# A change to a kernel

A Trainium2 kernel in raw Bass. Each change is traced through the code before it is run; then its result is given, and at the end why.

## The inputs

From the reference program:

~~~python
D_MODEL = 1024
BATCH = 1
SEQ = 256
DEPTH = 2
HEAD_DIM = 64
N_HEADS_A = 4
N_HEADS_B = 6
N_HEADS_C = 6
WIDTH_A = N_HEADS_A * HEAD_DIM
WIDTH_B = N_HEADS_B * HEAD_DIM
WIDTH_C = N_HEADS_C * HEAD_DIM
MIX_WIDTH = WIDTH_A + WIDTH_B + WIDTH_C
DIFF_DIM = HEAD_DIM // 2
ROPE_THETA = 500000.0
ROPE_FRACTION = 4
Q_BLOCK = 128
DILATED_CONFIGS = ((128, 1), (512, 4), (2048, 16))
SW_BLOCK = 64
GRID_W = 64
NA_ROWS_MAX = 8
NA_COLS = 16
D_FF_DENSE = 2816
N_EXPERTS = 8
TOP_K = 2
D_FF_EXPERT = 3584
N_DENSE = (DEPTH + 1) // 2
N_MOE = DEPTH // 2
DEEPNORM_ALPHA = (2 * DEPTH) ** 0.25
DEEPNORM_BETA = (8 * DEPTH) ** -0.25
LN_EPS = 1e-5
NEG = -1e30
kernel_name = 'hybrid_diff_dilated_natten_moe_encoder'
_drawn_inputs = setup_inputs
def setup_inputs(seed: int = 0) -> dict:
    key = jax.random.key(seed)
    ks = jax.random.split(key, 18)
    D = D_MODEL
    f32 = jnp.float32
    def nrm(k, shape, scale):
        return jax.random.normal(k, shape, f32) * scale
    col_scale = np.ones(3 * MIX_WIDTH, np.float32)
    off = 0
    for w in (WIDTH_A, WIDTH_B, WIDTH_C):
        col_scale[off + 2 * w: off + 3 * w] = DEEPNORM_BETA
        off += 3 * w
    return {
        'x': nrm(ks[0], (BATCH, SEQ, D), 1.0),
        'w_in': nrm(ks[1], (DEPTH, D, 3 * MIX_WIDTH), D ** -0.5) * jnp.asarray(col_scale),
        'w_out': nrm(ks[2], (DEPTH, MIX_WIDTH, D), MIX_WIDTH ** -0.5 * DEEPNORM_BETA),
        'beta_mix': 1.0 + nrm(ks[3], (DEPTH, MIX_WIDTH), 0.02),
        'diff_lambda': nrm(ks[4], (DEPTH, 4, DIFF_DIM), 0.1),
        'diff_norm_g': 1.0 + nrm(ks[5], (DEPTH, HEAD_DIM), 0.02),
        'na_rpb': nrm(ks[6], (DEPTH, N_HEADS_C, 2 * NA_ROWS_MAX - 1, 2 * NA_COLS - 1), 0.02),
        'ln1_g': 1.0 + nrm(ks[7], (DEPTH, D), 0.02),
        'ln1_b': nrm(ks[8], (DEPTH, D), 0.02),
        'ln2_g': 1.0 + nrm(ks[9], (DEPTH, D), 0.02),
        'ln2_b': nrm(ks[10], (DEPTH, D), 0.02),
        'ffn_w_gate': nrm(ks[11], (N_DENSE, D, D_FF_DENSE), D ** -0.5),
        'ffn_w_up': nrm(ks[12], (N_DENSE, D, D_FF_DENSE), D ** -0.5),
        'ffn_w_down': nrm(ks[13], (N_DENSE, D_FF_DENSE, D), D_FF_DENSE ** -0.5 * DEEPNORM_BETA),
        'moe_w_router': nrm(ks[14], (N_MOE, D, N_EXPERTS), D ** -0.5),
        'moe_w_gate': nrm(ks[15], (N_MOE, N_EXPERTS, D, D_FF_EXPERT), D ** -0.5),
        'moe_w_up': nrm(ks[16], (N_MOE, N_EXPERTS, D, D_FF_EXPERT), D ** -0.5),
        'moe_w_down': nrm(ks[17], (N_MOE, N_EXPERTS, D_FF_EXPERT, D), D_FF_EXPERT ** -0.5 * DEEPNORM_BETA),
    }
def setup_inputs(seed=0):
    import zlib
    import numpy as np
    out = dict(_drawn_inputs(seed))
    spreads = {}
    factors = {'beta_mix': 7.239, 'diff_lambda': 3.895, 'diff_norm_g': 8.0, 'na_rpb': 64.0}
    for name, (base, spread) in spreads.items():
        noise = np.random.default_rng([zlib.crc32(name.encode()), seed]).standard_normal(out[name].shape)
        drawn = base * np.exp(spread * noise) if base else spread * noise
        out[name] = __import__('jax').numpy.asarray(drawn.astype(out[name].dtype))
    for name, factor in factors.items():
        out[name] = (out[name] * factor).astype(out[name].dtype)
    return out
~~~

## The kernel

This version passes the check below. Parts that the changes do not touch are left out, as marked.

~~~python
from contextlib import ExitStack
import math
import numpy as np
import concourse.bass as bass
from concourse import mybir
P = 128
D = 1024
SEQ = 256
NT = SEQ // P
KT = D // P
DEPTH = 2
HD = 64
HA, HB, HC = 4, 6, 6
WA, WB, WC = HA * HD, HB * HD, HC * HD
# ... lines 15 to 18 left out
F_DENSE, F_EXP, NE = 2816, 3584, 8
# ... lines 20 to 23 left out
SMALL = P // 4
MAX_LARGE = min(NE, TOP * SEQ // (SMALL + 1))
CW = 512
# ... lines 27 to 43 left out
U_IN = 2 * IN_CHUNKS
U_OUT = D // 256
FFN_W = [CW] * (F_DENSE // CW) + [F_DENSE % CW]
U_FFN_COL = [2] * (F_DENSE // CW) + [1]
U_FFN = 2 * sum(U_FFN_COL) + F_DENSE // 256
BASE_IN = [0, U_IN + U_OUT + U_FFN]
BASE_OUT = [b + U_IN for b in BASE_IN]
# ... lines 51 to 91 left out
assert TOP * SEQ > NE * SMALL, "one expert at least is large, so that the first is"
# ... lines 93 to 109 left out
for _name, _w in (("ident", P), ("iota", P), ("before", P), ("ones", P), ("lower", NE * NE),
# ... lines 111 to 115 left out
def shape_table():
# ... lines 117 to 121 left out
    put("ident", np.eye(P))
# ... lines 123 to 147 left out
def encoder(nc, x, w_in, w_out, beta_mix, diff_lambda, diff_norm_g, na_rpb, ln1_g, ln1_b, ln2_g, ln2_b,
            ffn_w_gate, ffn_w_up, ffn_w_down, moe_w_router, moe_w_gate, moe_w_up, moe_w_down, table, out):
    ctx = ExitStack()
    with ctx:
# ... lines 152 to 159 left out
        xT_hi = sb("xT_hi", [P, KT, SEQ], F32R)
        xT_lo = sb("xT_lo", [P, KT, SEQ], F32R)
# ... lines 162 to 166 left out
        router_parts = sb("router_parts", [P, KT, 2 * NE], F32R)
# ... lines 168 to 176 left out
        with ExitStack() as s:
            proj = sb("proj", [P, NT, QKV], scope=s)
            qk_hi = sb("qk_hi", [P, 2 * KT, SEQ], F32R, scope=s)
            qk_lo = sb("qk_lo", [P, 2 * KT, SEQ], F32R, scope=s)
# ... lines 181 to 189 left out
            router = sb("router", [P, KT, NE], scope=s)
# ... lines 191 to 201 left out
        with ExitStack() as s:
            hT_hi = sb("hT_hi", [P, F_EXP // P, SEQ], F32R, scope=s)
            hT_lo = sb("hT_lo", [P, F_EXP // P, SEQ], F32R, scope=s)
            xs = sb("xs", [P, KT, SMALL], scope=s)
# ... lines 206 to 233 left out
        bank = ctx.enter_context(nc.psum_tensor("bank", [P, 8, CW], F32))
        rpb_dram = nc.dram_tensor("rpb_scratch", [DEPTH, 2, HC, 6, P], F32)
# ... lines 236 to 241 left out
        ident = const("ident")
# ... lines 243 to 247 left out
        hi_done = sem("hi_done")
# ... lines 249 to 252 left out
        t_hi = sem("t_hi")
        t_lo = sem("t_lo")
# ... lines 255 to 357 left out
            GROUPS += [(seg, kind, qt, pair) for pair in pairs]
        NG = len(GROUPS)
        SEG_END = [max(i for i, g in enumerate(GROUPS) if g[0] == seg) + 1 for seg in range(len(SEGMENTS))]
        NSEG = len(SEGMENTS)
        SUM_AT = {"a": 0, "b": 8, "c": 14}
        def prob_matrices(kind):
            return 1 if kind == "a" else 2
        def sum_column(kind, heads, i):
            return SUM_AT[kind] + (2 * heads[0] + i if kind == "a" else heads[i])
        SLOT_AT = {(4, 1): 0, (5, 0): 1, (5, 1): 2, (6, 0): 3, (6, 1): 4, (7, 0): 5, (7, 1): 6, (8, 0): 7,
                   (9, 0): 8, (9, 1): 9, (10, 0): 10, (10, 1): 11, (11, 0): 12, (11, 1): 13}
        SCORES_AT = {(3, 1): 0, (4, 0): 1, (4, 1): 2, (5, 0): 3, (5, 1): 4, (6, 0): 5, (6, 1): 6, (7, 0): 7,
                     (8, 0): 8, (8, 1): 9, (9, 0): 10, (9, 1): 11, (10, 0): 12, (10, 1): 13, (11, 0): 14, (11, 1): 15}
        EXPS_AT = {((2 * u + tt + 1) // 2, (tt + 1) % 2): a for (u, tt), a in SCORES_AT.items()}
        VALUES_AT = {(5, 0): 0, (5, 1): 1, (6, 0): 2, (6, 1): 3, (7, 0): 4, (7, 1): 5, (8, 0): 6, (8, 1): 7,
                     (9, 1): 8, (10, 0): 9, (10, 1): 10, (11, 0): 11, (11, 1): 12}
        QK_BEFORE = {(2, 1): (0, 1), (9, 1): (5,), (10, 0): (6,)}
        QK_BEHIND = {(7, 1): (2, 3), (8, 0): (4,), (11, 1): (7,)}
        QK_BANK = [2, 3, 0, 1, 2, 6, 7, 6]
        MERGED_IN = {(10, 1): 0, (11, 1): 1}
        MIXED_BANKS = (7, 6, 0, 1)
        FFN_BANKS = (2, 3, 0, 1)
        GATE, UP = 2, 0
        N_MERGED = 5
        def qk_tiles(k):
            if k < 2:
                return [(j, k) for j in range(4)]
            base, r = (4, k - 2) if k < 5 else (10, k - 5)
            if r < 2:
                return [(base + 3 * a + b, r) for a in range(2) for b in range(2)]
            return [(base + 3 * a + 2, tt) for a in range(2) for tt in range(NT)]
        def qk_part(t, k):
            if k < 2:
                return t[:, 0:4, k * P:(k + 1) * P]
            base, r = (4, k - 2) if k < 5 else (10, k - 5)
            v = t[:, base:base + 6, :].rearrange("p (a b) t -> p a b t", b=3)
            return v[:, :, 0:2, r * P:(r + 1) * P] if r < 2 else v[:, :, 2, :]
        def qk_psum_part(k):
            v = bank[:, QK_BANK[k], :]
            if k < 2:
                return v.rearrange("p (k t) -> p k t", t=P)
            if k in (4, 7):
                return v.rearrange("p (a t) -> p a t", a=2)
# ... lines 401 to 415 left out
        def _(sp):
            def load_tokens(tt):
                sp.dma_start(xtok[:, tt, :], x[0, tt * P:(tt + 1) * P, :]).then_inc(x_in[tt], 16)
            def load(n, src, free=None, first=True):
# ... lines 420 to 423 left out
                k = src.shape[1]
                to = raw[:, n % NR, :].rearrange("p (k n) -> p k n", k=k)
                if n in (BASE_IN[0], BASE_MOE) and first:
                    sp.dma_start(to[:, 0:k // 2, :], src[:, 0:k // 2, :]).then_inc(first_in, 16)
                    sp.dma_start(to[:, k // 2:, :], src[:, k // 2:, :]).then_inc(raw_in[n % NR], 16)
                else:
                    sp.dma_start(to, src).then_inc(raw_in[n % NR], 16)
# ... lines 431 to 436 left out
            for l in range(DEPTH):
                for u in range(U_IN):
# ... lines 439 to 442 left out
                    load(BASE_IN[l] + u, columns(w_in[l], u // 2, u % 2, 2, CW))
# ... lines 444 to 452 left out
            def expert_block(n, e, kind, c, part, free=None, first=False):
                if kind == "down":
                    src = moe_w_down[0, bass.ds(e, 1), c * 256:(c + 1) * 256, :]
                else:
                    w = moe_w_gate if kind == "gate" else moe_w_up
                    k = D // 2
                    src = w[0, bass.ds(e, 1), part * k:(part + 1) * k, c * CW:(c + 1) * CW]
                load(n, src.rearrange("o (k p) n -> p (o k) n", p=P), free, first)
            def expert_loads(units, order, e_large, e_small, off, off_l, again=None):
# ... lines 462 to 472 left out
                for j, u in enumerate(order):
                    who, i, kind, c, part = units[u]
                    if (who, i) not in experts:
                        at = sp.snap(e_large + i if who == "L" else e_small + i)
                        experts[who, i] = sp.value_load(work[0:1, bass.ds(at, 1)], min_val=0, max_val=NE - 1)
                        if j == 0:
                            first_at = at
# ... lines 480 to 517 left out
        def _(pool):
# ... lines 519 to 537 left out
            def toeplitz(l):
                pool.wait_ge(scratch_in, 32 * (l + 1))
                for rl in range(2):
                    src = bass.AP(tensor=rpb_dram, offset=(l * 2 + rl) * HC * 6 * P,
                                  ap=[[1, GRID_W], [P, HC * 6], [1, GRID_W]])
                    pool.dma_start(shifted[rl * GRID_W:(rl + 1) * GRID_W], src).then_inc(toeplitz_in, 16)
# ... lines 544 to 560 left out
            for l in range(DEPTH):
# ... lines 562 to 568 left out
                if l == 0:
                    pool.wait_ge(unit_used, BASE_IN[0] + 6)
                pool.dma_start(row[:], beta_mix[l:l + 1, :].broadcast_to([P, D])).then_inc(beta_in, 16)
                if l == 0:
                    pool.wait_ge(unit_used, BASE_IN[0] + 9)
# ... lines 574 to 583 left out
        @block.scalar
        def _(act):
            act.dma_start(tab[:, 0:P], table[:, 0:P]).then_inc(ident_in, 16)
            def split_hi(n):
                act.wait_ge(raw_in[n % NR], 16 * (n // NR + 1))
                if n >= NH:
                    act.wait_ge(unit_used, n - NH + 1)
                nc.scalar.activation(w_hi[:, n % NH, :], raw[:, n % NR, :], ACT.Copy).then_inc(hi_done, 1)
            HALVES = (slice(0, UNIT // 2), slice(UNIT // 2, UNIT))
            def first_split_hi(n, times):
                act.wait_ge(first_in, 16 * times)
                nc.scalar.activation(w_hi[:, n % NH, HALVES[0]], raw[:, n % NR, HALVES[0]], ACT.Copy).then_inc(first_hi, 1)
                act.wait_ge(raw_in[n % NR], 16 * (n // NR + 1))
                nc.scalar.activation(w_hi[:, n % NH, HALVES[1]], raw[:, n % NR, HALVES[1]], ACT.Copy).then_inc(hi_done, 1)
            def static_split(n):
                if n < BASE_MOE:
                    split_hi(n)
            def transposed(rnd, tt):
                for half in range(2):
                    g = 2 * tt + half
                    act.wait_ge(t_psum, 4 * rnd + g + 1)
                    nc.scalar.activation(xT_hi[:, 4 * half:4 * half + 4, tt * P:(tt + 1) * P],
                                         bank[:, FFN_BANKS[g], :].rearrange("p (k t) -> p k t", t=P), ACT.Copy).then_inc(t_hi, 1)
            def qk_group(l, k):
                act.wait_ge(qk_psum, 8 * l + k + 1)
                nc.scalar.activation(qk_part(qk_hi, k), qk_psum_part(k), ACT.Copy).then_inc(qk_hi_in, 1)
            def merged_group(l, m):
                act.wait_ge(m_psum, N_MERGED * l + m + 1)
                nc.scalar.activation(merged_part(qk_hi, m), merged_psum_part(m), ACT.Copy).then_inc(m_hi, 1)
            def proj_copy(l, u, tt):
                j = u // 2
                if tt == 0:
                    act.wait_ge(proj_psum, l * IN_CHUNKS + j + 1)
                else:
                    act.wait_ge(unit_used, BASE_IN[l] + u + 1)
                nc.scalar.activation(proj[:, tt, j * CW:(j + 1) * CW], bank[:, 6 + tt, :],
                                     ACT.Copy).then_inc(proj_in, 1)
            def exps(l, a):
                seg, kind, qt, heads = GROUPS[a]
                ga = l * NG + a
                act.wait_ge(max_done, ga + 1)
                if ga >= 2:
                    act.wait_ge(p_psum, ga - 1)
                for i in range(2):
                    at = sum_column(kind, heads, i)
                    src = bank[:, 2 * (ga % 2) + i, 0:SEQ] if kind == "a" else score[:, ga % 2, i, :]
                    ins = nc.scalar.activation(prob[:, ga % 2, i, :], src, ACT.Exp,
                                               bias=neg_max[:, ga % 4, i:i + 1],
                                               scale=DIFF ** -0.5 if kind == "a" else 1.0,
                                               accum_out=sums[:, qt, at:at + 1])
                ins.then_inc(exp_done, 1)
            def prob_copy(l, a):
# ... lines 636 to 640 left out
                nc.scalar.activation(probT[:, ga % 2, 0:n, :], bank[:, 4, 0:n * P].rearrange("p (n q) -> p n q", q=P),
                                     ACT.Copy).then_inc(p_in, 1)
# ... lines 643 to 646 left out
            def hidden_hi(c, w, cb, tts, off_c=0):
                act.wait_ge(h_psum, cb + c + 1 + off_c)
                for tt in tts:
                    n = w[c] // P
                    b = 4 + tt if len(tts) > 1 else 4 + c % 2
                    ins = nc.scalar.activation(hT_hi[:, 4 * c:4 * c + n, tt * P:(tt + 1) * P],
                                               bank[:, b, 0:w[c]].rearrange("p (k t) -> p k t", t=P), ACT.Copy)
# ... lines 654 to 672 left out
            for l in range(DEPTH):
# ... lines 674 to 680 left out
                for u in range(U_IN):
                    for tt in range(NT):
# ... lines 683 to 697 left out
                        if (u, tt) == (1, 1):
                            static_split(BASE_IN[l] + NH)
                        if 0 < u < U_IN - 1 and tt == 1:
                            static_split(BASE_IN[l] + u + NH)
# ... lines 702 to 732 left out
            def large_split(at, load, o, off, use):
                n, m = BASE_MOE + load[at[o]], BASE_MOE + o
                if o == 0 and at is LARGE_AT["trio"]:
# ... lines 736 to 741 left out
                if o >= NH:
                    act.wait_ge(unit_used, BASE_MOE + at[o - NH] + 1 + off)
                elif at is LARGE_AT["trio"]:
# ... lines 745 to 747 left out
                nc.scalar.activation(w_hi[:, m % NH, :], raw[:, n % NR, :], ACT.Copy).then_inc(hi_done, 1)
            def gathered(item):
                act.wait_ge(gather_psum, item + 1)
                nc.scalar.activation(xs[:], bank[:, 5, 0:KT * SMALL].rearrange("p (k j) -> p k j", j=SMALL),
                                     ACT.Copy).then_inc(g_in, 1)
            def small_half(c, kind, cs, used):
# ... lines 754 to 758 left out
                nc.scalar.activation(hid_s[P // 2:P, c % 2, :], bank[P // 2:P, 6 if kind == "gate" else 7, :],
                                     ACT.Copy).then_inc(s_half, 1)
# ... lines 761 to 763 left out
            def small_hidden(c, cs):
                act.wait_ge(s_psum, cs + (c + 1))
                nc.scalar.activation(hs[:, 4 * c:4 * c + 4, :],
                                     bank[:, 5, 0:4 * SMALL].rearrange("p (k j) -> p k j", j=SMALL),
                                     ACT.Copy).then_inc(s_in, 1)
# ... lines 769 to 774 left out
            def large_hidden_hi(c, tt, eb):
                act.wait_ge(e_psum, eb + (2 * c + tt + 1))
                nc.scalar.activation(hT_hi[:, 4 * c:4 * c + 4, tt * P:(tt + 1) * P],
                                     bank[:, 4, :].rearrange("p (k t) -> p k t", t=P), ACT.Copy).then_inc(e_hi, 1)
            def small_outputs(units, used):
                act.wait_ge(unit_used, used)
                nc.scalar.activation(yo[:], bank[:, small_out(units), :], ACT.Copy).then_inc(y_in, 1)
            def run_units(units, at, load, off, use, large, small):
                fix = act.snap if units is not TRIO else int
                for o in range(min(AHEAD, len(at))):
                    large_split(at, load, o, off, use)
# ... lines 786 to 788 left out
                for u, (who, i, kind, c, part) in enumerate(units):
# ... lines 790 to 804 left out
                    if u in at[0:-AHEAD]:
                        large_split(at, load, at.index(u) + AHEAD, off, use)
# ... lines 807 to 830 left out
        def _(dve):
# ... lines 832 to 834 left out
                ins.then_inc(dve_step, 1)
                dve.wait_ge(dve_step, steps[0])
            def split_lo(n, off=0):
                dve.wait_ge(hi_done, n + 1 + off)
                nc.vector.tensor_tensor(w_lo[:, n % NH, :], raw[:, n % NR, :], w_hi[:, n % NH, :].bitcast(F32),
                                        ALU.subtract).then_inc(lo_done, 1)
            HALVES = (slice(0, UNIT // 2), slice(UNIT // 2, UNIT))
            def first_split_lo(n, times):
                for half, (ready, count) in enumerate(((first_hi, times), (hi_done, n + 1))):
                    dve.wait_ge(ready, count)
                    h = HALVES[half]
                    ins = nc.vector.tensor_tensor(w_lo[:, n % NH, h], raw[:, n % NR, h], w_hi[:, n % NH, h].bitcast(F32),
                                                  ALU.subtract)
                ins.then_inc(lo_done, 1)
            def static_split(n):
                if n < BASE_MOE:
                    split_lo(n)
            def transposed(rnd, tt):
                for half in range(2):
                    g = 2 * tt + half
                    dve.wait_ge(t_hi, 4 * rnd + g + 1)
                    at = (slice(None), slice(4 * half, 4 * half + 4), slice(tt * P, (tt + 1) * P))
                    nc.vector.tensor_tensor(xT_lo[at], bank[:, FFN_BANKS[g], :].rearrange("p (k t) -> p k t", t=P),
                                            xT_hi[at].bitcast(F32), ALU.subtract).then_inc(t_lo, 1)
            def qk_group(l, k):
                dve.wait_ge(qk_hi_in, 8 * l + k + 1)
                nc.vector.tensor_tensor(qk_part(qk_lo, k), qk_psum_part(k), qk_part(qk_hi, k).bitcast(F32),
                                        ALU.subtract).then_inc(qk_lo_in, 1)
            def merged_group(l, m):
                dve.wait_ge(m_hi, N_MERGED * l + m + 1)
                nc.vector.tensor_tensor(merged_part(qk_lo, m), merged_psum_part(m), merged_part(qk_hi, m).bitcast(F32),
                                        ALU.subtract).then_inc(m_lo, 1)
            def masked_bias(l):
                dve.wait_ge(toeplitz_in, 32 * (l + 1))
                mask = const("mask_c").unsqueeze(1).broadcast_to([P, HC * 6, GRID_W])
                nc.vector.tensor_tensor(bias_c[:].rearrange("p h j c -> p (h j) c"), shifted[:, :, ::-1], mask,
                                        ALU.add).then_inc(bias_ready, 1)
            def rotary(c0, width, half, groups, name, rc, rs, chunk_count):
                dve.wait_ge(proj_in, chunk_count)
                cos = const("cos_" + name, NT, 2 * half).unsqueeze(2).broadcast_to([P, NT, groups, 2 * half])
                sin = const("sin_" + name, NT, half).unsqueeze(2).broadcast_to([P, NT, groups, half])
                v = proj[:, :, c0:c0 + groups * width].rearrange("p t (g w) -> p t g w", w=width)
                nc.vector.tensor_tensor(rc, v[:, :, :, 0:2 * half], cos, ALU.mult)
                nc.vector.tensor_tensor(rs[:, :, :, 0:half], v[:, :, :, half:2 * half], sin, ALU.mult)
                link(nc.vector.tensor_tensor(rs[:, :, :, half:2 * half], v[:, :, :, 0:half], sin, ALU.mult))
                nc.vector.tensor_tensor(v[:, :, :, 0:half], rc[:, :, :, 0:half], rs[:, :, :, 0:half], ALU.subtract)
                nc.vector.tensor_tensor(v[:, :, :, half:2 * half], rc[:, :, :, half:2 * half],
                                        rs[:, :, :, half:2 * half], ALU.add).then_inc(roped, 1)
            def split_router():
                nc.vector.tensor_copy(router_parts[:, :, 0:NE], router[:]).then_inc(wr_split, 1)
                dve.wait_ge(wr_split, 1)
                nc.vector.tensor_tensor(router_parts[:, :, NE:2 * NE], router[:], router_parts[:, :, 0:NE].bitcast(F32),
# ... lines 887 to 928 left out
            def heads_out(l, seg):
                kind, qt = SEGMENTS[seg]
                c0, w, b0 = {"a": (QA, WA, 0), "b": (QB, WB, WA), "c": (QC, WC, WA + WB)}[kind]
                at = qt * WA if kind == "a" else 0
                return qt, c0, w, b0, bank[:, 5, at:at + w].rearrange("p (h d) -> p h d", d=HD)
# ... lines 934 to 989 left out
            def normalise_halves(ln, tt, v, gains):
                halves = (slice(0, CW), slice(CW, D))
# ... lines 992 to 1009 left out
            def hidden_lo(c, w, cb, tts, off_c=0):
                dve.wait_ge(h_hi, cb + c + 1 + off_c)
                for tt in tts:
                    n = w[c] // P
                    b = 4 + tt if len(tts) > 1 else 4 + c % 2
                    at = (slice(None), slice(4 * c, 4 * c + n), slice(tt * P, (tt + 1) * P))
                    ins = nc.vector.tensor_tensor(hT_lo[at], bank[:, b, 0:w[c]].rearrange("p (k t) -> p k t", t=P),
                                                  hT_hi[at].bitcast(F32), ALU.subtract)
# ... lines 1018 to 1036 left out
            for l in range(DEPTH):
# ... lines 1038 to 1043 left out
                for u in range(U_IN):
                    for tt in range(NT):
                        if (u, tt) == (1, 1):
# ... lines 1047 to 1049 left out
                            static_split(BASE_IN[l] + NH)
# ... lines 1051 to 1072 left out
                        if 0 < u < U_IN - 1 and tt == 1:
                            static_split(BASE_IN[l] + u + NH)
# ... lines 1075 to 1093 left out
                if l == 0:
# ... lines 1095 to 1097 left out
                    norm_and_operand(1, FFN_BANKS, BASE_FFN + U_FFN - 1, 2)
            for tt in range(NT):
                for ch in range(2):
                    c = slice(ch * CW, (ch + 1) * CW)
# ... lines 1102 to 1184 left out
            def large_split(at, load, o, off, off_l):
                m = BASE_MOE + o
                if o == 0 and at is LARGE_AT["trio"]:
# ... lines 1188 to 1191 left out
                nc.vector.tensor_tensor(w_lo[:, m % NH, :], raw[:, (BASE_MOE + load[at[o]]) % NR, :],
# ... lines 1193 to 1219 left out
            def add_output(e, q, src):
                v = acc[:, q // 2, (q % 2) * CW:(q % 2 + 1) * CW]
                nc.vector.scalar_tensor_tensor(v, src, comb[:, q // 2, bass.ds(e, 1)], v, ALU.mult, ALU.add).then_inc(added, 1)
            def large_hidden_lo(c, tt, eb):
                dve.wait_ge(e_hi, eb + (2 * c + tt + 1))
                at = (slice(None), slice(4 * c, 4 * c + 4), slice(tt * P, (tt + 1) * P))
                nc.vector.tensor_tensor(hT_lo[at], bank[:, 4, :].rearrange("p (k t) -> p k t", t=P), hT_hi[at].bitcast(F32),
# ... lines 1227 to 1236 left out
            def run_units(units, at, load, off, off_l, large, small, done):
# ... lines 1238 to 1240 left out
                for o in range(min(AHEAD, len(at))):
                    large_split(at, load, o, off, off_l)
# ... lines 1243 to 1257 left out
                for u, (who, i, kind, c, part) in enumerate(units):
# ... lines 1259 to 1270 left out
                    if u in at[0:-AHEAD]:
                        large_split(at, load, at.index(u) + AHEAD, off, off_l)
# ... lines 1273 to 1310 left out
                                  dve.snap(n_trio * L_TRIO + r * L_PAIR), dve.snap(n_trio * 2 + r),
                                  dve.snap(n_trio * 3 + r), dve.snap(n_trio * 20 + r * 8 + ADDED_0))
                with dve.If(n_rest > 0):
                    with dve.Fori(0, n_rest) as i:
                        run_units(REST, LARGE_AT["rest"], LOAD_OF["rest"], dve.snap(n_trio * U_TRIO + n_pair * U_PAIR + i * U_REST), 0, 0,
                                  dve.snap(n_trio * 3 + n_pair + i), dve.snap(n_trio * 20 + n_pair * 8 + i * 4 + ADDED_0))
                dve.wait_ge(added, n_trio * 20 + n_pair * 8 + n_rest * 4 + ADDED_0)
                for tt in range(NT):
                    final_norm(tt)
        @block.tensor
        def _(pe):
            def with_hi(o, hi, lo, wh, start):
                nc.tensor.matmul(o, hi, wh, start=start, stop=False)
                nc.tensor.matmul(o, lo, wh, start=False, stop=False)
            def three(o, hi, lo, wh, wl, start, stop):
                nc.tensor.matmul(o, hi, wh, start=start, stop=False)
                nc.tensor.matmul(o, hi, wl, start=False, stop=False)
                return nc.tensor.matmul(o, lo, wh, start=False, stop=stop)
            def transpose_tile(rnd, tt, src, ready):
                for half in range(2):
                    ready(half)
                    for k in range(4):
                        ins = nc.tensor.transpose(bank[:, FFN_BANKS[2 * tt + half], k * P:(k + 1) * P], src(4 * half + k), ident)
                    ins.then_inc(t_psum, 1)
# ... lines 1335 to 1351 stand in the diff
                            pe.wait_ge(hi_done, n + g + 1 + off)
                        slot = (n + g) % NH
                        nk = KT // parts
                        wh = w_hi[:, slot, :].rearrange("p (k n) -> p k n", k=nk)
                        wl = w_lo[:, slot, :].rearrange("p (k n) -> p k n", k=nk)
                        t = slice(tt * P, (tt + 1) * P)
                        o = bank[:, b0 + tt, 0:width]
                        for k in range(nk):
# ... lines 1360 to 1366 stand in the diff
                            kt = part * nk + k
                            ins = nc.tensor.matmul(o, xh[:, kt, t], wl[:, k, :], start=False, stop=kt == KT - 1)
                        if tt == tts[-1]:
                            ins.then_inc(unit_used, 1)
                        if next_tile and g == after and tt != tts[-1]:
                            next_tile(tt + 1)
            def row_units(n, group, last, xh, xl, tts, banks, off=0, tile_ready=None, next_tile=None,
                          after=0):
                for tt in tts:
                    for g, i in enumerate(group):
                        if tile_ready:
                            tile_ready(tt, i * 4 // KT)
                        if tt == tts[0]:
                            pe.wait_ge(hi_done, n + g + 1 + off)
                        slot = (n + g) % NH
                        wh = w_hi[:, slot, :].rearrange("p (k n) -> p k n", k=4)
                        wl = w_lo[:, slot, :].rearrange("p (k n) -> p k n", k=4)
                        t = slice(tt * P, (tt + 1) * P)
                        for ch in range(2):
                            for k in range(2):
                                with_hi(bank[:, banks[2 * tt + ch], :], xh[:, 2 * i + k, t], xl[:, 2 * i + k, t],
                                        wh[:, 2 * k + ch, :], i == 0 and k == 0)
                        if tt == tts[0]:
                            pe.wait_ge(lo_done, n + g + 1 + off)
                        for ch in range(2):
                            for k in range(2):
                                ins = nc.tensor.matmul(bank[:, banks[2 * tt + ch], :], xh[:, 2 * i + k, t],
# ... lines 1394 to 1398 left out
                        if next_tile and g == after and tt != tts[-1]:
                            next_tile(tt + 1)
            def feed_forward(ub, w, w_col, cb, xh, xl, tts, off=0, off_c=0, first=None, gathering=None, last_added=None):
                def transposes(c):
# ... lines 1403 to 1405 left out
                    for tt in tts:
                        b = 4 + tt if len(tts) > 1 else 4 + c % 2
                        for k in range(w[c] // P):
                            ins = nc.tensor.transpose(bank[:, b, k * P:(k + 1) * P], hid[:, tt, k * P:(k + 1) * P], ident)
                    ins.then_inc(h_psum, 1)
                at = 0
                for c, parts in enumerate(w_col):
                    for kind in ("gate", "up"):
# ... lines 1414 to 1418 left out
                        if at == 0 and first:
                            column_units(ub, range(parts), parts, w[c], xh, xl, tts, b0, off, *first)
                        else:
                            for part in range(parts):
                                column_units(ub + at + part, [part], parts, w[c], xh, xl, tts, b0, off)
                        at += parts
                        if kind == "gate" and c > 0:
                            transposes(c - 1)
                n_rows = sum(w) // 256
                def bank_free(tt, half):
                    if tt == 1:
                        pe.wait_ge(hid_done, cb + len(w) + off_c)
                for group in row_groups(n_rows, tts):
                    i = group[0]
                    if i == 0:
                        pe.wait_ge(silu_done, cb + len(w) + off_c)
                    if i in (0, n_rows - 1 - (n_rows - 1) % 2):
                        pe.wait_ge(h_lo, cb + (len(w) - 1 if i == 0 else len(w)) + off_c)
                    row_units(ub + at + i, group, n_rows - 1, hT_hi, hT_lo, tts, FFN_BANKS, off,
                              bank_free if i == 0 else None)
                    if i == 0:
                        transposes(len(w) - 1)
                    if gathering and i == GATHER_AT:
# ... lines 1442 to 1448 stand in the diff
                wl = w_lo[:, slot, :].rearrange("p (k n) -> p k n", k=nk)
                if tt == 0 and n == 0:
                    pe.wait_ge(first_hi, 1)
                elif tt == 0:
                    pe.wait_ge(hi_done, n + 1)
                for k in range(nk):
# ... lines 1455 to 1463 stand in the diff
                    kt = part * nk + k
                    ins = nc.tensor.matmul(o, xT_hi[:, kt, t], wl[:, k, :], start=False, stop=kt == KT - 1)
                if tt == NT - 1:
                    ins.then_inc(unit_used, 1)
                elif part == 1:
                    ins.then_inc(proj_psum, 1)
            def out_half(l, i, tt, middle=None):
                n, last = BASE_OUT[l] + i, U_OUT - 1
                slot, t = n % NH, slice(tt * P, (tt + 1) * P)
                wh = w_hi[:, slot, :].rearrange("p (k n) -> p k n", k=4)
                wl = w_lo[:, slot, :].rearrange("p (k n) -> p k n", k=4)
                if tt == 0:
                    pe.wait_ge(hi_done, n + 1)
                for ch in range(2):
                    if i == tt == 0 and ch == 1:
                        pe.wait_ge(qk_lo_in, 8 * l + 8)
                    for k in range(2):
                        with_hi(bank[:, MIXED_BANKS[2 * tt + ch], :], qk_hi[:, 2 * i + k, t], qk_lo[:, 2 * i + k, t],
                                wh[:, 2 * k + ch, :], i == 0 and k == 0)
                    if middle and ch == 0:
                        middle()
# ... lines 1485 to 1494 left out
            def qk_group(l, k):
# ... lines 1496 to 1504 left out
                for j, (tile, tt) in enumerate(qk_tiles(k)):
                    c0 = QK_TILES[tile]
                    ins = nc.tensor.transpose(bank[:, QK_BANK[k], j * P:(j + 1) * P], proj[:, tt, c0:c0 + P], ident)
                ins.then_inc(qk_psum, 1)
            def merged_group(l, m):
                pe.wait_ge(merged, NSEG * l + m + 2)
                pe.wait_ge(p_in, l * NG + (11, 13, 16, 19, 20)[m])
                for j, (tile, tt) in enumerate(merged_tiles(m)):
                    c0 = MERGED_TILES[tile]
                    ins = nc.tensor.transpose(bank[:, 4, j * P:(j + 1) * P], proj[:, tt, c0:c0 + P], ident)
# ... lines 1515 to 1518 left out
            def scores(l, a):
# ... lines 1520 to 1525 left out
                for i, h in enumerate(heads):
# ... lines 1527 to 1529 left out
                    part = slice(base, base + size)
                    q, k = (q0 + h // 2, slice(qt * P, (qt + 1) * P)), k0 + h // 2
# ... lines 1532 to 1534 left out
            def prob_transposes(l, a):
# ... lines 1536 to 1547 left out
                for j in range(NT * prob_matrices(kind)):
                    i, kt = j // NT, j % NT
                    ins = nc.tensor.transpose(bank[:, 4, j * P:(j + 1) * P], prob[:, ga % 2, i, kt * P:(kt + 1) * P], ident)
                ins.then_inc(p_psum, 1)
            def weigh_values(l, a):
# ... lines 1553 to 1555 left out
                if seg > 0 and GROUPS[a - 1][0] != seg:
                    pe.wait_ge(o_read, l * NSEG + seg)
                if a in (0, SEG_END[1], SEG_END[3]):
                    pe.wait_ge(proj_in, l * IN_CHUNKS * NT + {0: 4, SEG_END[1]: 8, SEG_END[3]: 12}[a])
                v0 = {"a": VA, "b": VB, "c": VC}[kind]
                for i, h in enumerate(heads[0:prob_matrices(kind)]):
                    col = h * HD + (qt * WA if kind == "a" else 0)
                    for kt in range(NT):
                        ins = nc.tensor.matmul(bank[:, 5, col:col + HD], probT[:, ga % 2, i * NT + kt, :],
                                               proj[:, kt, v0 + h * HD:v0 + (h + 1) * HD],
                                               start=(kt == 0), stop=(kt == NT - 1))
                ins.then_inc(pv_done, 1)
            def token_tile(tt, kt):
                return xtok[:, tt, kt * P:(kt + 1) * P]
            pe.wait_ge(ident_in, 16)
            for l in range(DEPTH):
                tile_ready, next_tile, after = operand(
                    2 * l, token_tile,
                    lambda tt, half: (pe.wait_ge((ln_half, ln_done)[half], 2 * NT * l + tt + 1 - NT) if l
# ... lines 1575 to 1582 stand in the diff
                    for tt in range(NT):
                        if u % 2 == 0:
                            pe.wait_ge(proj_in, l * IN_CHUNKS * NT + u - 1 + tt)
                        if u == 10:
                            pe.wait_ge(qk_lo_in, 8 * l + 6 + tt)
                        m = MERGED_IN.get((u, tt))
                        column_half(BASE_IN[l] + u, u % 2, tt, 6, None if m is None else lambda: merged_group(l, m))
                        for k in QK_BEFORE.get((u, tt), ()):
                            qk_group(l, k)
                        if (u, tt) in SCORES_AT:
                            scores(l, SCORES_AT[u, tt])
                        if (u, tt) in SLOT_AT:
                            prob_transposes(l, SLOT_AT[u, tt])
                        if (u, tt) in VALUES_AT:
                            weigh_values(l, VALUES_AT[u, tt])
                        for k in QK_BEHIND.get((u, tt), ()):
                            qk_group(l, k)
                prob_transposes(l, 14)
                weigh_values(l, 13)
# ... lines 1602 to 1621 left out
                weigh_values(l, 19)
                out_half(l, 2, 0)
                merged_group(l, 4)
                out_half(l, 3, 0)
                pe.wait_ge(m_lo, N_MERGED * l + 5)
                out_half(l, 2, 1)
                out_half(l, 3, 1)
                making = operand(2 * l + 1, token_tile,
                                 lambda tt, half: pe.wait_ge((ln_half, ln_done)[half], 2 * NT * l + tt + 1), 1)
                if l == 0:
                    feed_forward(BASE_FFN, FFN_W, U_FFN_COL, 0, xT_hi, xT_lo, range(NT), first=making)
            def idle_products(count):
                for _ in range(count):
                    nc.tensor.matmul(bank[:, IDLE_BANK, :], xT_hi[:, 0, 0:P], xT_hi[:, 0:4, 0:P], start=True, stop=True)
            pe.wait_ge(wr_split, 2)
            tile_ready, next_tile, _ = making
            for tt in range(NT):
                if tt:
                    idle_products(10)
# ... lines 1641 to 1653 stand in the diff
            pe.wait_ge(consts_in, 16)
            before, ones = const("before"), const("ones")
            count, o = bank[:, 7, 0:NE], bank[:, 6, :]
            nc.tensor.matmul(count, ones, chosen[:, 0, :], start=True, stop=False)
            nc.tensor.matmul(count, ones, chosen[:, 1, :], start=False, stop=True).then_inc(count_psum, 1)
            nc.tensor.matmul(o[:, 0:NE], before, chosen[:, 0, :], start=True, stop=True)
            nc.tensor.matmul(o[:, NE:2 * NE], ones, chosen[:, 0, :], start=True, stop=False)
            nc.tensor.matmul(o[:, NE:2 * NE], before, chosen[:, 1, :], start=False, stop=True).then_inc(pos_psum, 1)
            idle_products(13)
            pe.wait_ge(routed, 1)
            n_trio = pe.value_load(work[0:1, AT_TRIO:AT_TRIO + 1], min_val=0, max_val=1)
            n_pair = pe.value_load(work[0:1, AT_PAIR:AT_PAIR + 1], min_val=0, max_val=MAX_LARGE)
            n_rest = pe.value_load(work[0:1, AT_REST:AT_REST + 1], min_val=0, max_val=NE)
            def gather(item):
                pe.wait_ge(sel_ready, item + 1)
                for kt in range(KT):
                    for tt in range(NT):
                        ins = nc.tensor.matmul(bank[:, 5, kt * SMALL:(kt + 1) * SMALL], xtok[:, tt, kt * P:(kt + 1) * P],
                                               sel[:, tt, 0:SMALL], start=(tt == 0), stop=(tt == NT - 1))
                ins.then_inc(gather_psum, 1)
            def transpose_sel():
                for tt in range(NT):
                    ins = nc.tensor.transpose(bank[:, 5, tt * P:(tt + 1) * P], sel[:, tt, :], ident)
                ins.then_inc(selT_psum, 1)
            def large_transposes(c, tt, cb, eb):
# ... lines 1679 to 1681 left out
                for k in range(4):
                    ins = nc.tensor.transpose(bank[:, 4, k * P:(k + 1) * P], hid[:, tt, k * P:(k + 1) * P], ident)
                ins.then_inc(e_psum, 1)
            def small_transposes(c):
                for k in range(4):
                    ins = nc.tensor.transpose(bank[:, 5, k * SMALL:(k + 1) * SMALL],
                                              hid_s[0:SMALL, c % 2, k * P:(k + 1) * P], ident[0:SMALL, 0:SMALL])
# ... lines 1689 to 1709 left out
            def scatter(q):
                tt, ch = q // 2, q % 2
                half = slice(ch * 2 * SMALL, (ch + 1) * 2 * SMALL)
                nc.tensor.matmul(bank[:, SCATTER_BANKS[q], :], selT[half, tt, :], yo[half, :],
                                 start=True, stop=True).then_inc(scatter_psum, 1)
            def run_units(units, load, off, off_l, use, large, small, done):
# ... lines 1716 to 1737 left out
                for u, (who, i, kind, c, part) in enumerate(units):
# ... lines 1739 to 1743 left out
                    if who == "L" and kind == "gate":
# ... lines 1745 to 1748 left out
                        column_units(m, [part], 2, CW, xT_hi, xT_lo, range(NT), 0, off_l, halves=u == 0 and units is TRIO)
                    elif who == "L" and kind == "up":
# ... lines 1751 to 1754 left out
                        column_units(m, [part], 2, CW, xT_hi, xT_lo, range(NT), NT, off_l)
# ... lines 1756 to 1833 left out
~~~

## The check

Each version is built for the chip and then run in the instruction-level simulator with its race detector on. The run must end, and the outputs must be finite and agree with the reference within bounds. A version can fail by a data race, a semaphore race, a deadlock, NaN or inf, wrong values, a read of memory that it has not written, or a refusal by the build. The simulator fills memory that was never written with NaN and refuses most reads of bytes that still belong to an earlier tile. The race detector takes semaphore waits and drains, with what follows from them, as order. Queue order serves between TensorE's matmuls and transposes, except in the row-tile case below; on another engine it does not order a compute instruction's write after an earlier compute instruction's read, whatever the distance. It also counts as data races, when nothing orders them, two engines on one PSUM bank and 32-partition quadrant, reads included; two matmuls from different row tiles of one tiling mode into one bank and quadrant; and two Pool instructions in which different Q7 cores both read or both write the same 16 partitions, the cores being counted from each operand's start partition. A wait on an engine's compute instruction covers its earlier compute instructions. Most reads of SBUF or PSUM bytes last written under another tensor's name are refused, padding included.

## Change 1, to the kernel above

~~~diff
--- before.py
+++ after.py
@@ -1335,17 +1335,18 @@
             def operand(rnd, src, ready, after=0):
                 def transposed(tt):
                     transpose_tile(rnd, tt, lambda kt: src(tt, kt), lambda half: ready(tt, half))
-                def tile_ready(tt, half):
+                def high_ready(tt, half):
                     pe.wait_ge(t_hi, 4 * rnd + 2 * tt + half + 1)
+                def low_ready(tt, half):
                     pe.wait_ge(t_lo, 4 * rnd + 2 * tt + half + 1)
                 transposed(0)
-                return tile_ready, transposed, after
+                return (high_ready, low_ready), transposed, after
             def column_units(n, group, parts, width, xh, xl, tts, b0, off=0, tile_ready=None, next_tile=None,
                              after=0, halves=False):
                 for tt in tts:
                     for g, part in enumerate(group):
                         if tile_ready:
-                            tile_ready(tt, part)
+                            tile_ready[0](tt, part)
                         if tt == tts[0] and halves:
                             pe.wait_ge(first_hi, 2)
                         elif tt == tts[0]:
@@ -1360,7 +1361,14 @@
                             kt = part * nk + k
                             if tt == tts[0] and halves and k == nk // 2:
                                 pe.wait_ge(hi_done, n + g + 1 + off)
-                            with_hi(o, xh[:, kt, t], xl[:, kt, t], wh[:, k, :], kt == 0)
+                            if tile_ready:
+                                nc.tensor.matmul(o, xh[:, kt, t], wh[:, k, :], start=kt == 0, stop=False)
+                            else:
+                                with_hi(o, xh[:, kt, t], xl[:, kt, t], wh[:, k, :], kt == 0)
+                        if tile_ready:
+                            tile_ready[1](tt, part)
+                            for k in range(nk):
+                                nc.tensor.matmul(o, xl[:, part * nk + k, t], wh[:, k, :], start=False, stop=False)
                         if tt == tts[0]:
                             pe.wait_ge(lo_done, n + g + 1 + off)
                         for k in range(nk):
@@ -1442,7 +1450,7 @@
                         gathering()
             def row_groups(n, tts):
                 return [[i] for i in range(n)] if len(tts) == 1 else [[i] for i in range(n - 2)] + [[n - 2, n - 1]]
-            def column_half(n, part, tt, b, middle=None):
+            def column_half(n, part, tt, b, middle=None, low_ready=None):
                 nk = KT // 2
                 slot, t, o = n % NH, slice(tt * P, (tt + 1) * P), bank[:, b + tt, :]
                 wh = w_hi[:, slot, :].rearrange("p (k n) -> p k n", k=nk)
@@ -1455,9 +1463,16 @@
                     kt = part * nk + k
                     if tt == 0 and n == 0 and k == nk // 2:
                         pe.wait_ge(hi_done, n + 1)
-                    with_hi(o, xT_hi[:, kt, t], xT_lo[:, kt, t], wh[:, k, :], kt == 0)
+                    if low_ready:
+                        nc.tensor.matmul(o, xT_hi[:, kt, t], wh[:, k, :], start=kt == 0, stop=False)
+                    else:
+                        with_hi(o, xT_hi[:, kt, t], xT_lo[:, kt, t], wh[:, k, :], kt == 0)
                     if middle and k == 1:
                         middle()
+                if low_ready:
+                    low_ready(tt, part)
+                    for k in range(nk):
+                        nc.tensor.matmul(o, xT_lo[:, part * nk + k, t], wh[:, k, :], start=False, stop=False)
                 if tt == 0:
                     pe.wait_ge(lo_done, n + 1)
                 for k in range(nk):
@@ -1575,8 +1590,8 @@
                                       else pe.wait_ge(x_in[tt], 16)), 1 if l else 0)
                 for tt in range(NT):
                     for part in range(2):
-                        tile_ready(tt, part)
-                        column_half(BASE_IN[l] + part, part, tt, 6)
+                        tile_ready[0](tt, part)
+                        column_half(BASE_IN[l] + part, part, tt, 6, None, tile_ready[1])
                         if tt == 0 and part == after:
                             next_tile(1)
                 for u in range(2, U_IN):
@@ -1641,13 +1656,16 @@
                     next_tile(tt)
                     idle_products(3)
                 logits = bank[:, 6, tt * 2 * NE:(tt + 1) * 2 * NE]
-                for kt in range(KT):
-                    if kt % (KT // 2) == 0:
-                        tile_ready(tt, kt // (KT // 2))
-                    t = slice(tt * P, (tt + 1) * P)
-                    nc.tensor.matmul(logits, xT_hi[:, kt, t], router_parts[:, kt, :], start=kt == 0, stop=False)
-                    ins = nc.tensor.matmul(logits[:, 0:NE], xT_lo[:, kt, t], router_parts[:, kt, 0:NE], start=False,
-                                           stop=kt == KT - 1)
+                t = slice(tt * P, (tt + 1) * P)
+                for half in range(2):
+                    kts = range(half * KT // 2, (half + 1) * KT // 2)
+                    tile_ready[0](tt, half)
+                    for kt in kts:
+                        nc.tensor.matmul(logits, xT_hi[:, kt, t], router_parts[:, kt, :], start=kt == 0, stop=False)
+                    tile_ready[1](tt, half)
+                    for kt in kts:
+                        ins = nc.tensor.matmul(logits[:, 0:NE], xT_lo[:, kt, t], router_parts[:, kt, 0:NE], start=False,
+                                               stop=kt == KT - 1)
             ins.then_inc(logit_psum, 1)
             idle_products(9)
             pe.wait_ge(chosen_ready, 1)
~~~

### Trace

**1. Hunks in order.**
- `operand`: `tile_ready` becomes a pair. `high_ready` waits only on `t_hi`, `low_ready` only on `t_lo`, with unchanged values.
- `column_units`: with a `tile_ready`, the `xh` by `wh` products come first, then the `t_lo` wait, then the `xl` by `wh` products. The output is `bank[:, b0 + tt, 0:width]`.
- `column_half`: the same split when `low_ready` is given, with output in bank `b + tt`.
- Layer loop: units 0 and 1 pass `tile_ready[1]`, with banks 6 and 7.
- Router: hi products of a half, then lo products, in bank 6, 16 columns per token tile.

**2. Shapes and callers.** `operand` returns `(high_ready, low_ready), transposed, after`. The layer loop unpacks three names and indexes the first. The router unpacks `making` as `tile_ready, next_tile, _` and indexes too. `feed_forward` passes `*first` into `column_units` after `off`, so the pair arrives as `tile_ready` and is indexed 0 and 1. The MoE calls of `column_units` pass no `tile_ready` and take the old `with_hi` branch. `row_units` still calls `tile_ready(tt, ...)` as a function, but its printed call passes `None` or `bank_free`, which is a plain function. No call breaks in the printed lines.

**3. Does each product read written data?** `xT_hi` for tile tt and half h is written by ACT, which increments `t_hi` to 4·rnd + 2·tt + h + 1. The high wait asks for exactly that. `xT_lo` is written by DVE under the same numbering in `t_lo`, and every `xl` product follows `tile_ready[1](tt, part)`. In `column_units` with parts=2, nk is 4: part 0 reads kt 0..3, the first half, and part 1 reads kt 4..7, the second. The operand data is covered.

**4. Accumulation flags.** For part 0, k=0 carries `start=True`, the other hi products accumulate, lo products carry `start=False`, and the `wl` products end with `stop` at kt=7. Part 1 has no start. The sum has the same terms in another order. In the router, `kt == 0` starts on all 16 columns; lo products add to columns 0..7. Tile 1's start clears bits of bank 6, where tile 0's sum is already complete; its data stays, as the Trainium skill's PSUM page states. Values are sound here.

**5. What else did the old `t_lo` wait order?** DVE's `transposed` computes `xT_lo[at]` from `bank[:, FFN_BANKS[g], :]` minus `xT_hi`. So the bank of a transposed group stays under a DVE read until `t_lo` arrives. With `FFN_BANKS = (2, 3, 0, 1)`, tile 0 uses bank 2 for half 0 and bank 3 for half 1; tile 1 uses 0 and 1. The question for each consumer is whether its output bank is one of these.

**6. Layer start, `column_half`.** At l=0, tt=0, part 0: wait `t_hi >= 1`, then the weight wait, then products into bank 6. DVE may still read bank 2. Banks differ. Tile 1 writes bank 7 while DVE may read banks 0 and 1. No overlap. At tt=0, part=0, `next_tile(1)` at l=0 transposes into banks 0 and 1, not under tile 0's reads. The following `qk_group` work (banks 2, 3) comes after unit 1, whose low waits have passed. This consumer holds.

**7. Router.** Output is bank 6, columns 0..31 in total. DVE reads banks 2, 3, 0, 1. Tile 1 transposes go to banks 0 and 1 as before. The idle products stand where they stood before relative to the waits on tile 0, except that `next_tile(1)` follows both of tile 0's low waits anyway. The value of `IDLE_BANK` is left out, but no idle product moved ahead of a low wait it used to follow. This also holds.

**8. Feed-forward first unit.** Here `tts = range(NT)`, `U_FFN_COL[0] = 2`, and the call is `column_units(ub, range(parts), parts, w[c], xh, xl, tts, b0, off, *first)`. The lines that set `b0` are left out, but `GATE, UP = 2, 0` is printed, and the first kind is `"gate"`. A cross-check is available: `making` has after=1, so `next_tile(1)` runs after tile 0's sum and transposes into banks 0 and 1. With b0=0 that would overwrite tile 0's gate sum in bank 0, which passing code cannot do. So b0=2, and tile 0 writes bank 2.

**9. Running that unit.** `operand(1, ...)`, rnd=1. PE `transposed(0)` fills bank 2 and increments `t_psum` to 5, then bank 3 and 6. ACT copies bank 2 to `xT_hi`, `t_hi` becomes 5. That one increment releases two parties:
- DVE: `dve.wait_ge(t_hi, 5)`, then the subtract reading the whole of bank 2, which raises `t_lo` to 5.
- PE: `tile_ready[0](0, 0)` waits `t_hi >= 4 + 0 + 0 + 1 = 5`, then `hi_done >= BASE_FFN + 1`, then the matmul with `start=True` into `bank[:, 2, 0:512]`.

The `t_lo >= 5` wait now comes after four such matmuls. Formerly it stood in front of the first.

**10. Could another wait close it?** `hi_done` is raised by ACT's weight split, whose waits are on `raw_in` and `unit_used`; neither follows DVE's subtract. `lo_done` is waited for only after the lo products. The PE waits on `ln_half` and `ln_done` precede the transposes. The left-out lines before the call may wait for a bank to be free, but at c=0 no earlier gate use exists that would follow this subtract, and the printed chain offers none. The subtract and the matmul are unordered, on one bank and on all four quadrants. The matmul can overwrite the transposed values before DVE reads them, and the skill's PSUM page counts a TensorE write beside a VectorE read there as a collision.

**11. Rest of the unit.** Tile 0 part 1 writes bank 2 again, which is free once `t_lo >= 5` has been met. Tile 1 writes bank 3, last read by DVE for `t_lo` 6, already waited for in tile 0's part 1. Only the first four products are exposed. On hardware, wrong `xT_lo` could follow; the detector meets the unordered pair first.

**12. Weighing.** Layer 0's attention phase should run through unchanged. The first fault is expected at the dense feed-forward's first gate unit: hi products into bank 2 beside DVE's subtract from bank 2. Wrong values would be a consequence and rank behind it. The only reserve is the unseen `b0` line and any wait next to it. The forecast is a data race.

Verdict before the run: it fails with a data race (chance of passing: 5 in 100).

### Result

The version failed with a data race.

~~~text
PsumBankConflict: PSUM bank conflict (core 0): PE WRITE(bank) and the earlier DVE READ(bank) both use PSUM bank 2, partitions 0-31, and nothing orders them: the earlier instruction is DVE instruction #155 and engine PE is only synchronized with DVE instructions through #153.
Prior Instruction I-4542 : DVE TensorTensor wait:S[t_hi]>=5 out=[dt.float32r@xT_lo_set:[[2048, 128], [256, 4], [1, 128]]] in=[dt.float32@bank_set+1024:[[4096, 128], [1, 512]], dt.float32@xT_hi_set:[[2048, 128], [256, 4], [1, 128]]] op=AluOpType.subtract  update:S[t_lo]++1
Current Instruction I-7928 :  PE Matmult wait:S[hi_done]>=17 out=[dt.float32@bank_set+1024:[[4096, 128], [1, 512]]] in=[dt.float32r@w_hi_set+2048:[[6144, 128], [1, 512]], dt.float32r@xT_hi_set:[[2048, 128], [1, 128]]] start_tensor_calc=True stop_tensor_calc=False tile_size=(128, 128) tile_position=(0, 0) 
~~~

## Trying a fix

Step 9 of the trace found it: the message's DVE TensorTensor behind `t_hi` 5 reads bank 2, and the PE Matmult behind `hi_done` 17 writes there. The first group's high products need its `t_lo` wait in front; every other group keeps its new order.

~~~diff
--- before.py
+++ after.py
@@ -1348,4 +1348,6 @@
                         if tile_ready:
                             tile_ready[0](tt, part)
+                            if tt == tts[0] and g == 0:
+                                tile_ready[1](tt, part)
                         if tt == tts[0] and halves:
                             pe.wait_ge(first_hi, 2)
~~~

The first write into bank 2 now follows `t_lo` 5, so DVE has finished reading it. Tile 0's second group writes bank 2 again, and tile 1 writes bank 3, freed by `t_lo` 6 in tile 0. The added wait repeats a later one, and its subtract needs only `t_hi`, so no deadlock arises. `column_half` and the router write banks 6 and 7. The left-out lines and a hidden later fault are the remaining risk, a small one. Chance of passing: 90 in 100.

The patched version passed the check.

The run confirms that the added wait on `t_lo` orders the pair and that no second fault stood behind it; the patched version was not run on a chip. It cures the fault. It gives up the overlap in one group only: the feed-forward's first gate group for tile 0 again waits for its low part before its high products. The other groups, `column_half` and the router keep the split.

## Why change 1 failed

Two engines may not use one PSUM bank and quadrant unordered, reads included: the check's text says so, and so does the Trainium skill's PSUM page. Before the change the old `tile_ready` waited for `t_lo` as well as `t_hi` in front of any product, which also kept gate out of its bank until the subtract had read it. By that page a chip can be harmed too, where the two overlap in time: `PSUM_COLLISION` and wrong read data. The product can also overwrite the source of `xT_lo` before it is read.

The trace in hindsight. Steps 5, 8 and 9 decided it, and they hold: the moved `t_lo` wait had also guarded the source bank, gate's output lies in bank 2, and `t_hi` 5 releases both parties. Step 8 inferred `b0` from `GATE, UP = 2, 0` and a cross-check, since the lines that set it are left out; the message's bank 2 settles it. Step 10 left open an unseen wait beside the call; the message's report that nothing orders the two settles that none covers the subtract. Steps 6 and 7 held the other two consumers safe, and the patched version passes with both left as the change made them.

To carry over. When a change delays a wait on a derived operand past the first products, check whether that wait also kept those products out of the PSUM bank the deriving engine still reads, at each caller with its own output bank.
